# Two-block conditioned encoder with attention, spatial gating and routed experts

A Trainium2 kernel in Tile, and a series of changes to it. Each change is traced through the code, then its result is given.

The kernel runs two blocks over 256 tokens of width 1024: layer 0 mixes tokens by attention, layer 1 by a spatial gating unit, and each is followed by sixteen routed experts taken in eight pairs. Conditioning comes from 48 `wada` tiles, all but layer 0's first eight consumed in order by `ada` through the list `ada_wait`; most are reduced on the vector engine into columns of `modc[l]`, and those in `ON_PE` are accumulated on the tensor engine and folded in by `ada_close`. Weights and large activations share the 18 slots of tag "w8", medium tiles the 8 slots of "w4", and PSUM is cut into four single banks ("b") and two double banks ("s"). The projections outside the experts split their operands into high and low parts and add three products. The code asks for `tc.manual_schedule()`, and the dependencies recorded on each tile order the engines and release its slot after the last reader.

## The inputs

The reference program's inputs, by name, type and shape:

~~~text
x: float32 [1, 256, 1024]
c: float32 [1, 1024]
norm_mix: float32 [2, 1024]
norm_ffn: float32 [2, 1024]
w_ada: float32 [2, 1024, 6144]
b_ada: float32 [2, 6144]
a_w_qkv: float32 [1, 1024, 2880]
a_w_o: float32 [1, 960, 1024]
b_w_in: float32 [1, 1024, 4096]
b_v_gain: float32 [1, 2048]
b_w_s: float32 [1, 8, 128, 128]
b_b_s: float32 [1, 8, 128]
b_w_o: float32 [1, 2048, 1024]
r_w_group: float32 [2, 1024, 4]
r_b_group: float32 [2, 4]
r_w_expert: float32 [2, 4, 1024, 4]
r_b_expert: float32 [2, 4, 4]
e_w_gate: float32 [2, 16, 1024, 256]
e_w_up: float32 [2, 16, 1024, 256]
e_w_down: float32 [2, 16, 256, 1024]
final_norm: float32 [1024]
~~~

## The kernel

This version passes the check below. Parts that the changes do not touch are left out, as marked.

~~~python
from contextlib import ExitStack
import concourse.bass as bass
import concourse.tile as tile
from concourse import mybir
from concourse._compat import with_exitstack
F32 = mybir.dt.float32
F32R = mybir.dt.float32r
BF16 = mybir.dt.bfloat16
I32 = mybir.dt.int32
U32 = mybir.dt.uint32
AF = mybir.ActivationFunctionType
OP = mybir.AluOpType
AX = mybir.AxisListType
PSUM = bass.MemoryType.PSUM
P = 128
D = 1024
T = 256
DC = D // P
NB = T // P
NH = 15
HD = 64
NE = 16
CAP = 32
SL = 2 * CAP
NEG = -1e30
EPS = 1e-6
W8, W4, K1 = 18, 8, 8
W2 = 8
F_Y = (3, 1)
RG = 1
I_LN = 1
W3 = 2
A_B = ((4, 0, 0, 0), (0, 0, 0, 0))
A_C = (1, 3, 5, 6)
A_G = ((0, 3), (1, 1), (2, 1), (3, 1))
A_J = (1, 2, 3, 4, 5, 6, 7)
A_V, A_S, A_O = (2, 3, 4, 5), (0, 1, 1, 1, 1, 1, 1, 1, 1, 0, 0, 1, 1), (0, 0, 0, 1, 1, 0, 0, 0)
A_L = (0, 1, 0, 0, 0, 0, 0, 0)
A_E = ((2, 1, 1, 0, 0, 0, 0, 0), (0, 0, 0, 0, 0, 0, 0, 0))
ON_PE = (tuple(range(12, 20)), tuple(range(0, 4)))
C_ID, C_IOTA, C_I16, C_G16, C_COS, C_SIN, C_FOLD, C_N = 0, 128, 160, 176, 192, 208, 224, 256
K_B, K_NORM, K_VG, K_C, K_S, K_N = 0, 96, 128, 144, 152, 160
@with_exitstack
def encoder(ctx: ExitStack, tc: tile.TileContext, a: dict, out: bass.AP, dbg=None):
    nc = tc.nc
    ctx.enter_context(tc.manual_schedule())
    const = ctx.enter_context(tc.tile_pool(name="const", bufs=1))
    w8 = ctx.enter_context(tc.tile_pool(name="w8", bufs=W8))
    w4 = ctx.enter_context(tc.tile_pool(name="w4", bufs=W4))
    k1 = ctx.enter_context(tc.tile_pool(name="k1", bufs=K1))
    sm = ctx.enter_context(tc.tile_pool(name="sm", bufs=3))
    ps = ctx.enter_context(tc.tile_pool(name="ps", bufs=1, space=PSUM))
    def big(name, shape=(P, 2048), dt=F32):
        return w8.tile(list(shape), dt, name=name, tag="w8")
    def mid(name, shape=(P, D), dt=F32):
        return w4.tile(list(shape), dt, name=name, tag="w4")
    def small(name, shape=(P, T), dt=F32):
        return k1.tile(list(shape), dt, name=name, tag="k1")
    def warm(n):
        p = bank("warm")
        for _ in range(n):
            mm(p, zeros.to_broadcast([P, P]), zeros.to_broadcast([P, 512]), start=True, stop=True)
    def load(name, src, shape=(P, 2048)):
        t = big(name, shape)
        nc.sync.dma_start(t, src)
        return t
    def bank(name, shape=(P, 512)):
        return ps.tile(list(shape), F32, name=name, tag="b", bufs=4)
    def bank2(name, shape=(P, 1024)):
        return ps.tile(list(shape), F32, name=name, tag="s", bufs=2)
    mm = nc.tensor.matmul
    V, S, G = nc.vector, nc.scalar, nc.gpsimd
    def rows(src, n):
        return bass.AP(tensor=src.tensor, offset=src.offset, ap=[[0, P], [1, n]])
    X = [const.tile([P, D], F32, name=f"X{b}") for b in range(NB)]
    cact = const.tile([P, D], F32, name="cact")
    cz = const.tile([P, DC, 37], F32, name="cz")
    G.memset(cz, 0.0)
    cst = const.tile([P, C_N], F32, name="cst")
    cols = const.tile([P, K_N], F32, name="cols")
    nc.sync.dma_start(cols, a["cols"])
    nc.sync.dma_start(cst, a["cst"][:, 0:C_N])
    trif = small("trif", (P, P))
# ... lines 84 to 86 left out
    rb = const.tile([P, 48], F32, name="rb")
    ident = cst[:, C_ID:C_ID + P]
    iota = cst[:, C_IOTA:C_IOTA + CAP]
    junk = const.tile([P, 512], BF16, name="junk")
    nhalf = const.tile([P, 1], F32, name="nhalf")
    G.memset(nhalf, -0.5)
    tri = const.tile([P, P], BF16, name="tri")
    G.tensor_copy(tri, trif)
    ones = const.tile([P, 1], BF16, name="ones")
    G.memset(ones, 1.0)
    zeros = const.tile([P, 1], BF16, name="zeros")
    G.memset(zeros, 0.0)
    sg = [const.tile([P, NB, 2, SL], F32, name=f"sg{i}") for i in range(2)]
    for t in sg:
        G.memset(t, 0.0)
    sx = const.tile([P, NB, 2, SL], F32R, name="sx")
    G.memset(sx.bitcast(F32), 0.0)
    modc = [const.tile([P, 48], F32, name=f"modc{l}") for l in range(2)]
    GS = {}
# ... lines 106 to 108 left out
    def ada_cols(l, i):
        if i < 8 and l:
            return (2 * i, 2 * i + 1)
        if i < 8:
            return (i, 8 + i)
        if i < 12:
            return (16 + 2 * (i - 8), 17 + 2 * (i - 8))
        if i < 20:
            return (24 + i - 12, 32 + i - 12)
        return (40 + 2 * (i - 20), 41 + 2 * (i - 20))
    def gains(l, f, j0, j1):
        if (l, f) not in GS:
            GS[l, f] = (const.tile([P, DC], F32, name=f"G{l}{f}"), const.tile([P, DC], F32, name=f"B{l}{f}"))
        g, b = GS[l, f]
        sh, sc = (24, 32) if f else (0, 8)
        kb = K_B + 48 * l
        kn = K_NORM + 16 * l + 8 * f
        for j in [slice(j0, j1)]:
            o = lambda base: slice(base + j0, base + j1)
            V.tensor_tensor(g[:, j], modc[l][:, o(sc)], cols[:, o(kb + sc)], op=OP.add)
            V.scalar_tensor_tensor(g[:, j], g[:, j], 1.0, cols[:, o(kn)], op0=OP.add, op1=OP.mult)
            V.tensor_tensor(b[:, j], modc[l][:, o(sh)], cols[:, o(kb + sh)], op=OP.add)
    gcol = {}
    def gate_col(l, f):
        ada_upto(24 * l + (24 if f else 12))
        c0 = 40 if f else 16
        gcol[l, f] = sm.tile([P, DC], F32, name="gcol")
        V.tensor_tensor(gcol[l, f], modc[l][:, c0:c0 + 8], cols[:, K_B + 48 * l + c0:K_B + 48 * l + c0 + 8], op=OP.add)
    def row_gate(l, f):
        if (l, f) not in gcol:
            gate_col(l, f)
        g = mid("gt")
        row_of(g, gcol[l, f])
        gt[l, f] = g
    def row_of(out, col):
        for h in range(2):
            p = bank("pgt", (P, 4, P))
            for j in range(4):
                nc.tensor.transpose(p[:, j, :], col[:, 4 * h + j:4 * h + j + 1].to_broadcast([P, P]), ident)
            S.activation(out[:, h * 512:(h + 1) * 512], p.rearrange("p a b -> p (a b)"), AF.Copy)
    ada_wait = []
    def ada_load(n):
        for _ in range(n):
            l, i = divmod(ada_next[0], 24)
            ada_next[0] += 1
            ada_wait.append((l, i, load("wada", a["w_ada"][l, i])))
    def ada(n, ahead=0):
        for _ in range(n):
            if not ada_wait:
                ada_load(1)
            l, i, w = ada_wait.pop(0)
            if i in ON_PE[l]:
                ada_mm(l, i, w)
            else:
                ada_tile(l, i, w)
                if i == 19 or (l, i) == (1, 7):
                    gains(l, int(i == 19), 0, 8)
        ahead = min(ahead, 24 - ada_next[0] + len(ada_wait))
        if ahead > len(ada_wait):
            ada_load(ahead - len(ada_wait))
    acc, rows_done = {}, []
    def ada_mm(l, i, w):
# ... lines 171 to 177 left out
               stop=(i == i1), skip_group_check=True)
        if i == i1:
            t = mid("arow", (P, 512))
            S.activation(t, acc[l], AF.Copy)
            rows_done.append((l, i0 // 2, (i1 + 1 - i0) // 2, t))
    def ada_close():
        while rows_done:
            l, r0, n, t = rows_done.pop(0)
            p = bank("pcol", (P, 4, n))
            for q in range(4):
                mm(p[:, q, :], t[:, q * P:(q + 1) * P], cst[:, C_FOLD:C_FOLD + n], start=True, stop=True)
            V.tensor_copy(modc[l][:, 4 * r0:4 * (r0 + n)].rearrange("p (r q) -> p q r", q=4), p)
            if l == 0:
                gains(l, 1, 0, 8)
    def ada_tile(l, i, w):
        for h, c in enumerate(ada_cols(l, i)):
            V.scalar_tensor_tensor(w[:, h * D:(h + 1) * D], w[:, h * D:(h + 1) * D], 1.0, cact, op0=OP.mult, op1=OP.mult,
                                   accum_out=modc[l][:, c:c + 1])
    def ada_upto(n):
        while ada_next[0] - len(ada_wait) < n:
            ada(1)
        ada_close()
    def square(src, n, ss):
        S.activation(junk, src[:, n * 512:(n + 1) * 512], AF.Square, scale=1.0 / 32.0,
                     accum_out=ss[:, n:n + 1])
    def rstd(ss):
        V.scalar_tensor_tensor(ss[:, 2:3], ss[:, 0:1], EPS, ss[:, 1:2], op0=OP.add, op1=OP.add)
        r = sm.tile([P, 1], F32, name="rstd")
        G.tensor_tensor(r, ss[:, 2:3], nhalf, op=OP.pow)
        return r
    def sums():
        return [sm.tile([P, 3], F32, name="ss") for b in range(NB)]
    def turn_x(xT, b, h, eng):
        p = bank("ptr", (P, 4, P))
        for j in range(4):
            nc.tensor.transpose(p[:, j, :], X[b][:, (4 * h + j) * P:(4 * h + j + 1) * P], ident)
        o = xT[:, 4 * h:4 * h + 4, b * P:(b + 1) * P]
        if eng is S:
            S.activation(o, p, AF.Copy)
        else:
            eng.tensor_copy(o, p)
    def turn_all(squares=True):
        xT = big("xT", (P, DC, T))
        for h in range(2):
            for b in range(NB):
                turn_x(xT, b, h, V if h == squares else S)
                if squares and h == 0:
                    square(X[b], 1, fin[b])
        return xT, [rstd(fin[b]) for b in range(NB)]
    def row_scale(rs):
        p = bank("prs", (P, T))
        for b in range(NB):
            nc.tensor.transpose(p[:, b * P:(b + 1) * P], rs[b].to_broadcast([P, P]), ident)
        r = small("rsr")
        V.tensor_copy(r, p)
        return r
    def natural(x):
        return x.rearrange("p (m r) -> p r m", r=2)
    def parity(x):
        return x.rearrange("p (r m) -> p r m", r=2)
    def modulate(l, j, xT, rsr, hx, w, n, done=None):
        g, bb = GS[l, 0]
        t = small("hj")
        if l:
            V.scalar_tensor_tensor(t, xT[:, j, :], g[:, j:j + 1], rsr, op0=OP.mult, op1=OP.mult)
        else:
            V.scalar_tensor_tensor(parity(t), natural(xT[:, j, :]), g[:, j:j + 1], natural(rsr), op0=OP.mult,
                                   op1=OP.mult)
        fresh = not done
        if fresh:
            done = mid("whi", dt=F32R), mid("wlo", dt=F32R)
            S.activation(done[0][:, :n], w, AF.Copy)
        S.activation(hx[0][:, j, :], t, AF.Identity, bias=bb[:, j:j + 1])
        V.scalar_tensor_tensor(hx[1][:, j, :], t, bb[:, j:j + 1], hx[0][:, j, :].bitcast(F32), op0=OP.add,
                               op1=OP.subtract)
        if fresh:
            V.tensor_tensor(done[1][:, :n], w, done[0][:, :n].bitcast(F32), op=OP.subtract)
        return [done]
    def split(w, n, m=P):
        hi, lo = mid("whi", dt=F32R), mid("wlo", dt=F32R)
        S.activation(hi[:m, :n], w, AF.Copy)
        V.tensor_tensor(lo[:m, :n], w, hi[:m, :n].bitcast(F32), op=OP.subtract)
        return hi, lo
    def residual(y, g, b, n):
        sl = slice(n * 512, (n + 1) * 512)
        t = mid("rt", (P, 512))
        V.tensor_tensor(t, y[:, sl], g[:, sl], op=OP.mult)
        V.tensor_tensor(X[b][:, sl], X[b][:, sl], t, op=OP.add)
        if (b, n) == (0, 0):
            fin[:] = sums()
        if n == 0:
            square(X[b], n, fin[b])
    RT = {}
    def router_load(l):
        RT[l] = small("wr", (P, DC, 32))
        nc.sync.dma_start(RT[l], a["w_r"][l])
    def router_prep(l):
        ada_upto(24 * l + 20)
        g, bb = GS[l, 1]
        wr = RT[l]
        wg = const.tile([P, DC, 32], F32, name="wg", tag="wg", bufs=1)
        V.tensor_tensor(wg, wr, g[:, :, None].to_broadcast([P, DC, 32]), op=OP.mult)
        p = bank("plb", (P, 24))
        for k in range(DC):
            mm(p, bb[:, k:k + 1].to_broadcast([P, P]), wr[:, k, 0:24], start=(k == 0), stop=(k == 7))
        lb = sm.tile([P, 24], F32, name="lb", bufs=1)
        V.tensor_tensor(lb, p, rb[:, 24 * l:24 * l + 24], op=OP.add)
        RT[l] = (wg, lb)
    def three(x, w):
        return ((x[0], w[0]), (x[1], w[0]), (x[0], w[1]))
    WTS = {}
    def weights(l, p, part):
        w = WTS.setdefault((l, p), {})
        if part not in w and p < 8:
            w[part] = True
            if part < 2:
                for e in range(2):
                    w[e, part] = load("wgu", a["e_gu"][l, 2 * p + e, part])
            else:
                for e in range(2):
                    w[2, e] = load("wdn", a["e_dn"][l, 2 * p + e], (P, 2, D))
    def attention():
        csil = sm.tile([P, DC], F32, name="csil", bufs=1)
# ... lines 301 to 319 left out
        def acc(b, n):
            return pq[b, n][:, :480] if n < 2 else pk[b][:, (n - 2) * 512:(n - 2) * 512 + 480]
        def project(o, j, w):
            for b in range(NB):
                for i, (x_, w_) in enumerate(three(hx, w)):
                    for n in range(2):
                        mm(o(b, n), x_[:, j, b * P:(b + 1) * P], w_[:, n * 480:(n + 1) * 480],
                           start=(j == 0 and i == 0), stop=(j == 7 and i == 2))
# ... lines 328 to 341 left out
        QK = [big("QK", (P, 30, HD)) for b in range(NB)]
# ... lines 343 to 351 left out
        VV = big("VV", (P, NB, 960))
        QT = [big("QT", (P, 8, T)) for _ in range(2)]
        def rope(b):
            r1, r2 = QK[b][:, :, 0:8], QK[b][:, :, 8:16]
            cos = cst[:, None, C_COS + 8 * b:C_COS + 8 * b + 8].to_broadcast([P, 30, 8])
            sin = cst[:, None, C_SIN + 8 * b:C_SIN + 8 * b + 8].to_broadcast([P, 30, 8])
            t = mid("rope", (P, 4, 30, 8))
            V.tensor_tensor(t[:, 0], r1, cos, op=OP.mult)
            V.tensor_tensor(t[:, 1], r2, sin, op=OP.mult)
            V.tensor_tensor(t[:, 2], r2, cos, op=OP.mult)
            V.tensor_tensor(t[:, 3], r1, sin, op=OP.mult)
            V.tensor_tensor(r1, t[:, 0], t[:, 1], op=OP.subtract)
            V.tensor_tensor(r2, t[:, 2], t[:, 3], op=OP.add)
        def turn_qk(b, u):
            p = bank2("pT", (P, 8, P))
            for c in range(8):
                w = P if c < 7 else HD
                src = QK[b].rearrange("p h d -> p (h d)")[:, u * 960 + c * P:u * 960 + c * P + w]
                nc.tensor.transpose(p[:w, c, :], src, ident)
            sl = slice(b * P, (b + 1) * P)
            S.activation(QT[u][:, 0:7, sl], p[:, 0:7, :], AF.Copy)
            V.tensor_copy(QT[u][:HD, 7, sl], p[:HD, 7, :])
        pav, PT, prob, tot = {}, {}, {}, {}
        mask = []
        def score(s):
            h, qb = divmod(s, 2)
            p = bank2("pS")
            own = slice(qb * P, (qb + 1) * P)
            for g, (c0, keys) in enumerate(((128, slice(0, T)), (512, own), (384, own))):
                i = 3 * h + g
                r = slice((i % 2) * HD, (i % 2) * HD + HD)
                mm(p[:, c0:c0 + keys.stop - keys.start], QT[0][r, i // 2, own], QT[1][r, i // 2, keys],
                   start=True, stop=True)
            return p
        def soften(s, p):
            e = mid("prob", (P, 512))
            mn = sm.tile([P, 1], F32, name="mn")
            V.tensor_tensor_reduce(e, p[:, 128:640], mask[0][:, s % 2, :], -0.125, -NEG, OP.add, OP.min, mn)
            tot[s] = sm.tile([P, 1], F32, name="tot")
            S.activation(e, e, AF.Exp, bias=mn, scale=-1.0, accum_out=tot[s])
            prob[s] = e
        def normalise(s):
            ri = sm.tile([P, 1], F32, name="ri")
            V.reciprocal(ri, tot.pop(s))
            V.tensor_scalar_mul(prob[s], prob[s], ri)
        def turn(s):
            h, qb = divmod(s, 2)
            if qb == 0:
                PT[h] = PT[h - 1] if h % 2 else big("PT", (P, 2, 4, T))
            e = prob.pop(s)
            p = bank("pP", (P, 4, P))
            for c in range(4):
                nc.tensor.transpose(p[:, c, :], e[:, c * P:(c + 1) * P], ident)
            S.activation(PT[h][:, h % 2, :, qb * P:(qb + 1) * P], p, AF.Copy)
# ... lines 406 to 426 left out
        for j in range(DC):
# ... lines 428 to 430 left out
                if j == 5:
                    mask.append(load("mask", a["mask"], (P, NB, 512)))
                vs[j + 1] = split(wv[(j + 1) // 2 * 2][:, (j + 1) % 2, :], 960)
            else:
                soften(0, score(0))
            project(lambda b, n: pv[b, n][:, :480], j, vs.pop(j))
            if j < 2:
                rope(j)
            elif 3 <= j < 7:
                turn_qk((j - 3) % 2, (j - 3) // 2)
            if j in A_V:
                ada(1)
            if j == 5:
                S.activation(sm.tile([P, 1], F32, name="tot"), nhalf, AF.Exp)
            if j == 7:
                gate_col(0, 0)
                ada(0, 3)
        router_load(0)
        nc.sync.dma_start(rb, rows(a["rb"], 48))
        for b in range(NB):
            for n in range(2):
                o = VV[:, b, n * 480:(n + 1) * 480]
                if n:
                    V.tensor_copy(o, pv[b, n][:, :480])
                else:
                    S.activation(o, pv[b, n][:, :480], AF.Copy)
        ox = (big("ohi", (P, 8, T), F32R), big("olo", (P, 8, T), F32R))
        wo = {}
        def load_wo(i):
            if i < 3:
                wo[i] = load("wo", a["w_o"][2 * i * P:(2 * i + 2) * P, :].rearrange("(k p) d -> p k d", p=P), (P, 2, D))
            else:
                wo[i] = big("wo", (P, 2, D))
                nc.sync.dma_start(wo[i][:, 0, :], a["w_o"][6 * P:7 * P, :])
                nc.sync.dma_start(wo[i][:HD, 1, :], a["w_o"][7 * P:7 * P + HD, :])
        def split_wo(c):
            m = P if c < 7 else HD
            return split(wo[c // 2][:m, c % 2, :], D, m)
        y, ws = [], {}
        def project_out(c):
            m = P if c < 7 else HD
            for d in (c, c + 1, c + 2):
                if d < 8 and d not in ws:
                    if d % 2 == 0 and d // 2 not in wo:
                        load_wo(d // 2)
                    ws[d] = split_wo(d)
            if c < 6:
                for b in range(NB):
                    proj_out(y, b, ox, ws[c], c, m, c == 0, False)
        for s in range(1, 13):
            if s < 10:
                p = score(s)
            if A_S[s]:
                ada(1, 3)
            if 2 <= s < 12:
                turn(s - 2)
            if 1 <= s < 11:
                normalise(s - 1)
            if s < 10:
                soften(s, p)
            if s >= 4 and s % 2 == 0:
                values((s - 4) // 2)
            if s in (6, 8):
                load_wo(s // 2 - 3)
            if s == 8:
                ws[0] = split_wo(0)
            if s == 9:
                ada_close()
            if s >= 10:
                if s == 10:
                    y += [bank2("y") for b in range(NB)]
                project_out(s - 10)
        for c in range(3, 8):
            project_out(c)
            ada(A_O[c], 3 if c < 7 else 0)
            if c == 4:
                row_gate(0, 0)
                weights(0, 0, 0)
                weights(0, 0, 1)
            if c == 6:
                router_prep(0)
                weights(0, 0, 2)
            if c == 7:
                weights(0, 1, 0)
                weights(0, 1, 1)
                ada_load(4)
        for n in range(2):
            for b in range(NB):
                for c in (6, 7):
                    proj_out(y, b, ox, ws[c], c, P if c < 7 else HD, False, c == 7, (n,))
                residual(y[b], gt[0, 0], b, n)
    def proj_out(y, b, x, w, c, m, first, last, ns=(0, 1)):
        for i, (x_, w_) in enumerate(three(x, w)):
            for n in ns:
                mm(y[b][:, n * 512:(n + 1) * 512], x_[:m, c, b * P:(b + 1) * P], w_[:m, n * 512:(n + 1) * 512],
                   start=(first and i == 0), stop=(last and i == 2))
    IN, INS = {}, {}
    def in_load(j):
        if j not in IN:
            IN[j] = load("win", a["w_in"][j])
    def in_split(j, u):
        if (j, u) not in INS:
            INS[j, u] = split(IN[j][:, u * D:(u + 1) * D], D)
        return INS[j, u]
    def gating():
# ... lines 536 to 541 left out
        def acc(b, n):
            return pq[b, n] if n < 2 else pk[b][:, (n - 2) * 512:(n - 1) * 512]
        win, ws = {}, {}
        def fetch_load(t):
            if t < 8 and t not in win:
                win[t] = load("win", a["w_in"][8 + t])
        def fetch(i):
            if i < 16:
                t = i // 2
                fetch_load(t)
                ws[i] = split(win[t][:, (i % 2) * D:(i % 2 + 1) * D], D)
        wo, wos = {}, {}
        def fetch_o(c):
            if c < 16:
                if c % 2 == 0:
                    wo[c // 2] = load("bwo", a["b_wo"][c // 2], (P, 2, D))
                wos[c] = split(wo[c // 2][:, c % 2, :], D)
        for j in range(DC):
# ... lines 560 to 565 left out
            if j in A_J:
                ada(1)
            wj = modulate(1, j, xT, rsr, hx, IN[j][:, 0:D], D, INS.get((j, 0)))
            wj.append(in_split(j, 1))
            for u in range(2):
                for b in range(NB):
                    for i, (x_, w_) in enumerate(three(hx, wj[u])):
                        for n in range(2):
                            mm(acc(b, 2 * u + n), x_[:, j, b * P:(b + 1) * P], w_[:, n * 512:(n + 1) * 512],
                               start=(j == 0 and i == 0), stop=(j == 7 and i == 2))
        vv = [big("vv") for b in range(NB)]
        gx = ([big("ghi", (P, 8, T), F32R) for _ in range(2)], [big("glo", (P, 8, T), F32R) for _ in range(2)])
        st = [sm.tile([P, 4, 6], F32, name="bst") for b in range(NB)]
# ... lines 579 to 581 left out
            for b in range(NB):
                S.activation(vv[b][:, n * 512:(n + 1) * 512], acc(b, n), AF.Gelu)
                V.bn_stats(st[b][:, n, :], vv[b][:, n * 512:(n + 1) * 512])
        def layer_norm():
            mv = [sm.tile([P, 2], F32, name="bmv") for b in range(NB)]
            r = [sm.tile([P, 2], F32, name="lrs") for b in range(NB)]
            for b in range(NB):
                V.bn_aggr(mv[b], st[b].rearrange("p a b -> p (a b)"))
                V.tensor_scalar_add(r[b][:, 0:1], mv[b][:, 1:2], EPS)
                G.tensor_tensor(r[b][:, 1:2], r[b][:, 0:1], nhalf, op=OP.pow)
            for b in range(NB):
                V.tensor_scalar(vv[b], vv[b], mv[b][:, 0:1], r[b][:, 1:2], op0=OP.subtract, op1=OP.mult)
        ada(1)
        wb = big("wb", (P, 2, 8, P))
        wsb, bsb = wb[:, 0], wb[:, 1]
        nc.sync.dma_start(wsb, a["w_s"])
        row_of(bsb.rearrange("p a b -> p (a b)"), cols[:, K_S:K_S + 8])
        uT = {}
        held = []
        def gate_split():
            while held:
                c, tf = held.pop(0)
                hi = gx[0][c // 8][:, c % 8, :]
                S.activation(hi, tf, AF.Copy)
                V.tensor_tensor(gx[1][c // 8][:, c % 8, :], tf, hi.bitcast(F32), op=OP.subtract)
        def gate_chunk(c):
            gate_split()
            p = bank("pvs", (P, T))
            for b in range(NB):
                mm(p[:, b * P:(b + 1) * P], vv[b][:, c * P:(c + 1) * P], wsb[:, c // 2, :], start=True, stop=True)
            t = small("gch", (P, NB, P))
            V.scalar_tensor_tensor(t, p.rearrange("p (b q) -> p b q", b=NB), cols[:, K_VG + c:K_VG + c + 1],
                                   bsb[:, c // 2:c // 2 + 1, :].to_broadcast([P, NB, P]), op0=OP.mult, op1=OP.add)
            tf = t.rearrange("p b q -> p (b q)")
            V.tensor_tensor(tf, tf, uT[c // 4][:, c % 4, :], op=OP.mult)
            held.append((c, tf))
        for n in range(4):
            pu = [bank("pu", (P, 2, T)) for _ in range(2)]
            for q in range(4):
# ... lines 621 to 624 left out
                if i >= 14:
                    fetch_o(i - 14)
                w = ws.pop(i)
                for k in range(2):
                    kc = 2 * q + k
                    for f in range(4):
                        for u, (x_, w_) in enumerate(three(hx, w)):
                            mm(pu[f // 2][:, f % 2, :], w_[:, k * 512 + f * P:k * 512 + (f + 1) * P], x_[:, kc, :],
                               start=(kc == 0 and u == 0 and f % 2 == 0), stop=(kc == 7 and u == 2),
                               skip_group_check=True)
                if n > 0:
                    gate_chunk(4 * (n - 1) + q)
                if (n, q) in A_G:
                    ada(1)
            uT[n] = mid("uT", (P, 4, T))
            for u in range(2):
                S.activation(uT[n][:, 2 * u:2 * u + 2, :], pu[u], AF.Gelu)
        y = [bank2("y") for b in range(NB)]
        for c in range(16):
            fetch_o(c + 2)
            if c in (0, 2, 3, 4):
                gate_chunk(12 if c == 0 else 11 + c)
            elif c in (1, 5):
                gate_split()
            xg = (gx[0][c // 8], gx[1][c // 8])
            for b in range(NB):
                if c < 14:
                    proj_out(y, b, xg, wos[c], c % 8, P, c == 0, False)
            if c in A_C:
                ada(min(1, 48 + len(ada_wait) - ada_next[0]))
            if c == 9:
                row_gate(1, 0)
            if c == 8:
                router_load(1)
# ... lines 659 to 667 left out
    def experts(l):
# ... lines 669 to 682 left out
        def low(b):
            V.scalar_tensor_tensor(xlo[:, b, :], X[b], rs[b], xhi[:, b, :].bitcast(F32), op0=OP.mult,
                                   op1=OP.subtract)
        pt = bank("plt", (P, NB, 32))
        L = sm.tile([P, NB, 24], F32, name="L", bufs=1)
        for b in range(NB):
            mm(pt[:, b, :], lt[:, b * P:(b + 1) * P], cst[:, C_FOLD:C_FOLD + 32], start=True, stop=True)
        ada(A_B[l][0])
        if l == 0:
            ada_load(3)
        y = [bank2("y") for b in range(NB)]
        fills = [(b, n) for b in range(NB) for n in range(2)]
        def fill(k):
            for _ in range(k):
                b, n = fills.pop(0)
                sl = slice(n * 512, (n + 1) * 512)
                if l:
                    mm(y[b][:, sl], ident, X[b][:, sl], start=True, stop=False, skip_group_check=True)
                else:
                    mm(y[b][:, sl], zeros.to_broadcast([P, P]), zeros.to_broadcast([P, 512]), start=True, stop=False,
                       skip_group_check=True)
        def gate_at(i):
            if RG == i:
                row_gate(l, 1)
# ... lines 707 to 711 left out
        m8 = sm.tile([P, 2, NB, 8], F32, name="m8", bufs=1)
        i8 = sm.tile([P, 2, NB, 8], U32, name="i8", bufs=1)
# ... lines 714 to 719 left out
        ls = sm.tile([P, NB, NE], F32, name="ls", bufs=1)
# ... lines 721 to 726 left out
        oh = sm.tile([P, 2, NB, NE], F32, name="oh", bufs=1)
        for k in range(2):
            V.tensor_tensor(oh[:, k], i16, i8[:, 1, :, k:k + 1].to_broadcast([P, NB, NE]), op=OP.is_equal)
        a16 = sm.tile([P, NB, NE], BF16, name="a16", bufs=1)
        V.tensor_tensor(a16, oh[:, 0], oh[:, 1], op=OP.add)
        pr = bank("pr", (P, NB, NE))
        for b in range(NB):
# ... lines 734 to 744 left out
        rk = sm.tile([P, NB, NE], F32, name="rk", bufs=1)
        V.tensor_tensor(rk, pr, a16, op=OP.mult)
        sel = mid("sel", (P, NB, NE, CAP), F32R)
        for h in range(2):
            for b in range(NB):
                es = slice(8 * h, 8 * h + 8)
                V.tensor_tensor(sel[:, b, es, :], iota[:, None, :].to_broadcast([P, 8, CAP]),
                                rk[:, b, es, None].to_broadcast([P, 8, CAP]), op=OP.is_equal)
            if h == 0:
                low(1)
        mb = sm.tile([P, NB, 8], F32, name="mb", bufs=1)
        V.tensor_reduce(mb, pc.rearrange("p b (q e) -> p b q e", e=2), axis=AX.X, op=OP.max)
        def weigh(p):
            t = sg[p % 2]
            es = slice(2 * p, 2 * p + 2)
            for b in range(NB):
                G.tensor_tensor(t[:, b, :, b * CAP:(b + 1) * CAP], sel[:, b, es, :].bitcast(F32),
                                gf[:, b, es, None].to_broadcast([P, 2, CAP]), op=OP.mult)
            return t
        xeT, pgu = {}, {}
        def gather(o, d0, d1):
            pg = {}
            for d in range(d0, d1):
                if d % 4 == 0:
                    xeT[o, d // 4] = big("xeT", (P, 4, 8, SL))
                pg[d] = bank("pg", (P, 8, SL))
            for xi, b, x_ in ((0, 0, xhi), (0, 1, xhi), (1, 0, xlo), (1, 1, xlo)):
                for d in range(d0, d1):
                    mm(pg[d][:, :, b * CAP:(b + 1) * CAP], x_[:, b, d * P:(d + 1) * P],
                       sel[:, b, 8 * o:8 * o + 8, :], start=(b == 0 and xi == 0), stop=(xi == 1),
                       skip_group_check=True)
            for d in range(d0, d1):
                t = xeT[o, d // 4][:, d % 4]
                if d % 2:
                    S.activation(t, pg[d], AF.Identity, bias=bb[:, d:d + 1], scale=g[:, d:d + 1])
                else:
                    V.tensor_scalar(t, pg[d], g[:, d:d + 1], bb[:, d:d + 1], op0=OP.mult, op1=OP.add)
        def gate_up(p, o, x, between=None):
            n = 512 // len(o)
            for i, t in enumerate(o):
                for k in range(DC):
                    if between and k == 7:
                        between()
                    for e in range(2):
                        c = (k % 4) * 512 + i * n
                        mm(t[e * SL:(e + 1) * SL, 0:n], x(k, e), WTS[l, p][e, k // 4][:, c:c + n],
                           start=(k == 0), stop=(k == 7), skip_group_check=True)
        def slots(src, t=None):
            t = bank("pst", (P, T)) if t is None else t[:, 0:T]
            for b in range(NB):
                nc.tensor.transpose(t[:, b * P:(b + 1) * P], src[:, b].rearrange("p e c -> p (e c)"), ident)
            gs_ = sm.tile([P, 1], F32, name="gs", bufs=4)
            S.activation(junk[:, :T], t, AF.Copy, accum_out=gs_)
            st = small("ST", dt=F32R)
            V.tensor_scalar(st, t, 0.0, None, op0=OP.is_gt)
            return gs_, st
        def activate(gate, up, gs_):
            s = small("silu")
            S.activation(s, gate, AF.Silu)
            V.scalar_tensor_tensor(s, up, gs_, s, op0=OP.mult, op1=OP.mult)
            return s
        def turn(s, t=None):
            t = bank("pat", (P, 2, P)) if t is None else t[:, 0:T].rearrange("p (f q) -> p f q", f=2)
            for f in range(2):
                nc.tensor.transpose(t[:, f, :], s[:, f * P:(f + 1) * P], ident)
            o = small("atT", (P, 2, P))
            V.tensor_copy(o, t)
            return o
        def down(p, at, ts=(None, None), Y=None, last=False):
            hi, lo, w = Y or (mid("yhi", dt=F32R), mid("ylo", dt=F32R), mid("yw"))
            for n in range(2):
                t = bank("pd") if ts[n] is None else ts[n]
                for f in range(2):
                    for e in range(2):
# ... lines 819 to 822 left out
                V.tensor_tensor(w[:, sl], t, gt[l, 1][:, sl], op=OP.mult)
                if not last or n == 0:
                    S.activation(hi[:, sl], w[:, sl], AF.Copy)
                if not last:
                    V.tensor_tensor(lo[:, sl], w[:, sl], hi[:, sl].bitcast(F32), op=OP.subtract)
            if last:
                sl = slice(0, 512)
                V.tensor_tensor(lo[:, sl], w[:, sl], hi[:, sl].bitcast(F32), op=OP.subtract)
            return hi, lo, w
        def scatter(st, Y, first, last, bs=(0, 1), ns=(0, 1)):
            for b in bs:
                for xi in range(2):
                    for n in ns:
                        mm(y[b][:, n * 512:(n + 1) * 512], st[:, b * P:(b + 1) * P],
                           Y[xi][:, n * 512:(n + 1) * 512], start=(first and xi == 0),
                           stop=(last and xi == 1), skip_group_check=True)
        def extra(p):
            v = nc.values_load(nx[0:1, p:p + 1], min_val=0, max_val=3)
            with tc.If(v > 0):
                rx = sm.tile([P, NB, 2], F32, name="rx", bufs=1)
                V.tensor_copy(rx, rk[:, :, 2 * p:2 * p + 2])
                with tc.For_i(0, v, 1):
# ... lines 845 to 855 left out
                    for n in range(2):
                        t = tx[n]
                        for b in range(NB):
                            for xi, x_ in enumerate((xhi, xlo)):
                                mm(t, sxf[:, b, :], x_[:, b, n * 512:(n + 1) * 512], start=(b == 0 and xi == 0),
                                   stop=(b == 1 and xi == 1))
                        if n:
                            V.tensor_copy(xr[:, n * 512:(n + 1) * 512], t)
                        else:
                            S.activation(xr[:, n * 512:(n + 1) * 512], t, AF.Copy)
                    Y = mid("yhi", dt=F32R), mid("ylo", dt=F32R), mid("yw")
                    xe = Y[2].rearrange("p (d s) -> p d s", d=DC)
                    for h in range(2):
# ... lines 869 to 871 left out
                        for j in range(4):
                            d = 4 * h + j
                            if h:
                                V.tensor_scalar(xe[:, d, :], t[:, j, :], g[:, d:d + 1], bb[:, d:d + 1],
                                                op0=OP.mult, op1=OP.add)
                            else:
                                S.activation(xe[:, d, :], t[:, j, :], AF.Identity, bias=bb[:, d:d + 1],
                                             scale=g[:, d:d + 1])
                    gs_, st = slots(gx, tx[1])
                    gate_up(p, (tx[2], tx[0]), lambda k, e: xe[:, k, e * SL:(e + 1) * SL])
                    Y = down(p, turn(activate(tx[2][:, 0:T], tx[0][:, 0:T], gs_), tx[1]), (tx[0], tx[2]), Y)
                    for n in range(2):
# ... lines 884 to 889 left out
        for d in range(0, 8, 2):
            gather(0, d, d + 2)
        mc = sm.tile([P, 2, 8], F32, name="mc", bufs=1)
        V.tensor_tensor(mc[:, 0, :], mb[:, 0, :], mb[:, 1, :], op=OP.max)
        nx = sm.tile([P, 8], I32, name="nx", bufs=1)
        V.tensor_scalar(mc[:, 1, :], mc[:, 0, :], CAP + 0.5, None, op0=OP.is_gt)
        V.scalar_tensor_tensor(mc[:, 1, :], mc[:, 0, :], 2 * CAP + 0.5, mc[:, 1, :], op0=OP.is_gt, op1=OP.add)
        V.scalar_tensor_tensor(nx, mc[:, 0, :], 3 * CAP + 0.5, mc[:, 1, :], op0=OP.is_gt, op1=OP.add)
        z = sm.tile([P, NB, 5], F32, name="z", bufs=1)
        V.tensor_tensor(z[:, :, 0:4], L[:, :, 0:4], m8[:, 0, :, 0:1].to_broadcast([P, NB, 4]), op=OP.subtract)
        V.tensor_tensor(z[:, :, 4:5], m8[:, 1, :, 1:2], m8[:, 1, :, 0:1], op=OP.subtract)
        S.activation(z, z, AF.Exp)
        dn = sm.tile([P, 2, NB], F32, name="dn", bufs=1)
        V.tensor_reduce(dn[:, 0, :], z[:, :, 0:4], axis=AX.X, op=OP.add)
        V.tensor_scalar_add(dn[:, 1, :], z[:, :, 4], 1.0)
        V.reciprocal(dn, dn)
        V.tensor_tensor(dn[:, 0, :], dn[:, 0, :], dn[:, 1, :], op=OP.mult)
        V.tensor_tensor(dn[:, 1, :], dn[:, 0, :], z[:, :, 4], op=OP.mult)
        for k in range(2):
            V.tensor_tensor(oh[:, k], oh[:, k], dn[:, k, :, None].to_broadcast([P, NB, NE]), op=OP.mult)
        gf = sm.tile([P, NB, NE], F32, name="gate", bufs=1)
        V.tensor_tensor(gf, oh[:, 0], oh[:, 1], op=OP.add)
        nxt = None
        sgn = weigh(0)
        ada(A_B[l][3])
        prev = None
        for p in range(8):
            if p:
                ada(A_E[l][p])
                if l == 0:
                    ada_load(A_L[p])
                first = None
            else:
                def first():
                    nonlocal nxt
                    ada(A_E[l][0] // 2)
                    nxt = slots(sgn)
                    ada(A_E[l][0] // 2)
            pgu[p] = bank("pgu")
            gate_up(p, [pgu[p]], lambda k, e: xeT[p // 4, k // 4][:, k % 4, 2 * (p % 4) + e, :], first)
            weights(l, p + 1, 2)
            if p == 0:
                sgn = weigh(1)
            gs_, st = nxt
            if p > 3:
                weights(l, p + 2, 0)
            if l == 1 and p == 7:
                FN.append(load("fn", rows(a["fn"], D), (P, D)))
            extra(p)
            weights(l, p + 2, 0)
            weights(l, p + 2, 1)
            act = activate(pgu[p][:, 0:T], pgu[p][:, T:2 * T], gs_)
            if p == 0:
                gather(1, 0, 2)
            if p + 1 < 8:
                nxt = slots(sgn)
                if p + 2 < 8:
                    sgn = weigh(p + 2)
            if 0 < p < 4:
                gather(1, 2 * p, 2 * p + 2)
            if prev:
                scatter(*prev, False, False, (0,))
            at = turn(act)
            if prev:
                scatter(*prev, False, False, (1,))
            prev = (st, down(p, at, last=p == 7))
        if l == 0:
            in_load(0)
            ada_load(1)
            in_split(0, 0)
        st, Y = prev
# ... lines 961 to 967 left out
    def refresh(y):
        fin[:] = sums()
        for b in range(NB):
            for n in range(2):
                sl = slice(n * 512, (n + 1) * 512)
                V.tensor_tensor(X[b][:, sl], y[b][:, sl], X[b][:, sl], op=OP.add)
                square(X[b], n, fin[b])
    def store(y):
# ... lines 976 to 980 left out
        r = [sm.tile([P, 1], F32, name="rstd") for b in range(NB)]
        for b in range(NB):
            V.tensor_scalar_add(ss[b][:, 1:2], ss[b][:, 0:1], EPS)
            G.tensor_tensor(r[b], ss[b][:, 1:2], nhalf, op=OP.pow)
            V.tensor_tensor(z[:, b, :], y[b], FN[0], op=OP.mult)
        for b in range(NB):
# ... lines 987 to 1001 left out
def _layout(np, i):
    f = lambda n: np.asarray(i[n])
    ada = f("w_ada").transpose(0, 2, 1).reshape(2, 6, DC, P, D)
    tiles = []
    for s in (0, 3):
        tiles.append(np.stack([ada[:, s], ada[:, s + 1]], axis=3))
        if s == 0:
            tiles[0][1, 4:8] = ada[1, 1].reshape(4, 2, P, D).transpose(0, 2, 1, 3)
# ... lines 1010 to 1058 left out
def kernel(**inputs):
    import numpy as np
    import concourse.bacc as bacc
    from concourse.bass_utils import run_bass_kernel_spmd
    arrays = _layout(np, inputs)
    nc = bacc.Bacc("TRN2", target_bir_lowering=False, num_devices=1)
    a = {n: nc.dram_tensor(n, v.shape, F32, kind="ExternalInput").ap() for n, v in arrays.items()}
    out = nc.dram_tensor("out", (T, D), F32, kind="ExternalOutput").ap()
    with tile.TileContext(nc) as tc:
        encoder(tc, a, out)
    r = run_bass_kernel_spmd(nc, [arrays], core_ids=[0])
    return r.results[0]["out"].reshape(1, T, D)
~~~

## The check

Each version is built for the chip and then run in the instruction-level simulator with its race detector on. The run must end, and the outputs must be finite and agree with the reference within bounds. A version can fail by a data race (a PSUM bank conflict among them), a semaphore race, a deadlock, NaN or inf, wrong values, a read of memory that it has not written, or a refusal by the build. The simulator fills memory that was never written with NaN and refuses most reads of bytes that still belong to an earlier tile. Tile gives a tile its slot at its first write; tiles of one tag take their slots in the order in which the code first writes them, while other ready work may be reordered; a deadlock over slots is found when the kernel is built.

## Change 1, to the kernel above

~~~diff
--- before.py
+++ after.py
@@ -36,7 +36,7 @@
 A_J = (1, 2, 3, 4, 5, 6, 7)
 A_V, A_S, A_O = (2, 3, 4, 5), (0, 1, 1, 1, 1, 1, 1, 1, 1, 0, 0, 1, 1), (0, 0, 0, 1, 1, 0, 0, 0)
 A_L = (0, 1, 0, 0, 0, 0, 0, 0)
-A_E = ((2, 1, 1, 0, 0, 0, 0, 0), (0, 0, 0, 0, 0, 0, 0, 0))
+A_E = ((1, 2, 1, 0, 0, 0, 0, 0), (0, 0, 0, 0, 0, 0, 0, 0))
 ON_PE = (tuple(range(12, 20)), tuple(range(0, 4)))
 C_ID, C_IOTA, C_I16, C_G16, C_COS, C_SIN, C_FOLD, C_N = 0, 128, 160, 176, 192, 208, 224, 256
 K_B, K_NORM, K_VG, K_C, K_S, K_N = 0, 96, 128, 144, 152, 160
@@ -922,9 +922,8 @@
             else:
                 def first():
                     nonlocal nxt
-                    ada(A_E[l][0] // 2)
                     nxt = slots(sgn)
-                    ada(A_E[l][0] // 2)
+                    ada(A_E[l][0])
             pgu[p] = bank("pgu")
             gate_up(p, [pgu[p]], lambda k, e: xeT[p // 4, k // 4][:, k % 4, 2 * (p % 4) + e, :], first)
             weights(l, p + 1, 2)
~~~

In the first layer's expert loop, this change makes `first()` call `slots(sgn)` before a single `ada` step and moves the other step to `p == 1`. Two things are to be checked: whether every "w8" tile first written during `p == 0` gets a slot while one more `wada` tile stays held, and whether `ada_wait` still delivers layer 1's tiles so that `modc[1]` is complete before `gains(1, 0)`.

When the layer 0 loop starts, `ada_load(3)` has left three `wada` tiles. With `wgu` of pairs 0 and 1 (8), `wdn` of pair 0 (2), `xeT[0, 0]` and `xeT[0, 1]` (2), and `xhi` and `xlo`, each the size of a `big` tile (2), 17 of 18 "w8" slots are held. `first()` now consumes one `wada`, so two stay. `gate_up`, here and again inside `extra(0)`, frees pair 0's four `wgu`; `weights` adds two `wdn` and four `wgu`: 2 + 4 + 8 + 2 + 2 = 18.

`gather(1, 0, 2)` next writes `xeT[1, 0]`, a nineteenth tile, from the vector engine for `d == 0` and the scalar engine for `d == 1`. Both `wada` are read by `ada` at `p == 1`, behind that vector write under `tc.manual_schedule()`. Pair 0's `wdn` waits for `turn`, whose `V.tensor_copy` is also behind it. Pairs 1 and 2, the old `xeT`, `xhi` and `xlo` have later readers still.

The order in `ada_wait` is intact: `p == 1` would take (1, 5) and (1, 6), and `p == 2` (1, 7) with `gains(1, 0)`. No slot comes free to let `p == 1` begin.

Verdict: it deadlocks.

Result: the version deadlocked.

~~~text
DeadlockException: Deadlock detected!
Tile xeT_1698 (needed by I-1710, InstActivation from kernel.py::779) is waiting for a slot of tag 'w8' of pool 'w8' (bufs=18); all of that tag's slots are held by wada_1381, wada_1383, wdn_1248, wdn_1250, wdn_1546, wdn_1548, wgu_1252, wgu_1254, wgu_1256, wgu_1258, wgu_1687, wgu_1689, wgu_1691, wgu_1693, xeT_1448, xeT_1473, xhi_1351, xlo_1352.
If the tiles on a line above must be live at the same time, raise bufs= for their tag or give some of them another tag.
  line 1066, in kernel: with tile.TileContext(nc) as tc:
~~~

## Change 2, to the kernel above

~~~diff
--- before.py
+++ after.py
@@ -128,17 +128,13 @@
             V.tensor_tensor(g[:, j], modc[l][:, o(sc)], cols[:, o(kb + sc)], op=OP.add)
             V.scalar_tensor_tensor(g[:, j], g[:, j], 1.0, cols[:, o(kn)], op0=OP.add, op1=OP.mult)
             V.tensor_tensor(b[:, j], modc[l][:, o(sh)], cols[:, o(kb + sh)], op=OP.add)
-    gcol = {}
-    def gate_col(l, f):
+    def row_gate(l, f):
         ada_upto(24 * l + (24 if f else 12))
         c0 = 40 if f else 16
-        gcol[l, f] = sm.tile([P, DC], F32, name="gcol")
-        V.tensor_tensor(gcol[l, f], modc[l][:, c0:c0 + 8], cols[:, K_B + 48 * l + c0:K_B + 48 * l + c0 + 8], op=OP.add)
-    def row_gate(l, f):
-        if (l, f) not in gcol:
-            gate_col(l, f)
+        col = sm.tile([P, DC], F32, name="gcol")
+        V.tensor_tensor(col, modc[l][:, c0:c0 + 8], cols[:, K_B + 48 * l + c0:K_B + 48 * l + c0 + 8], op=OP.add)
         g = mid("gt")
-        row_of(g, gcol[l, f])
+        row_of(g, col)
         gt[l, f] = g
     def row_of(out, col):
         for h in range(2):
@@ -440,10 +436,7 @@
                 turn_qk((j - 3) % 2, (j - 3) // 2)
             if j in A_V:
                 ada(1)
-            if j == 5:
-                S.activation(sm.tile([P, 1], F32, name="tot"), nhalf, AF.Exp)
             if j == 7:
-                gate_col(0, 0)
                 ada(0, 3)
         router_load(0)
         nc.sync.dma_start(rb, rows(a["rb"], 48))
~~~

This change folds `gate_col` into `row_gate`, so the layer 0 gate column is formed at `c == 4` of the output projection, and removes an early dummy `Exp`. Two things are to be checked: whether columns 16 to 23 of `modc[0]` are complete when `row_gate(0, 0)` reads them, and whether the "tot" tiles, now one fewer, keep each sum until `normalise` reads it.

Columns 16 to 23 of `modc[0]` come from tiles 8 to 11, which `ON_PE[0]` excludes, so `ada_tile` writes them on the vector engine. `row_gate(0, 0)` begins with `ada_upto(12)`, whose loop runs `ada` until twelve tiles are consumed, and only then forms `col`. Between their writing and `c == 4`, `ada_close` writes columns 24 to 39 and tiles 20 to 23 write 40 to 47, so nothing overwrites them. The tracked dependency on `modc[0]` supplies the wait between the vector instructions. The eight transposes of `row_of` read `col` at once, and `gt[0, 0]` is first read in `residual`, after the loop over `c`.

The "tot" tag has three slots in `sm`. `soften(s)` writes `tot[s]`, and `normalise(s)` reads it one trip later, ahead of that trip's `soften`, so the next sum is written behind the read and reuse of a slot lies three tiles away. The removed tile had no reader. Its `Exp` held no data either: the Trainium skill, "ScalarE: Activation LUTs", states that a compiler pass puts a table load before every activation that needs one.

Verdict: it passes the check.

Result: the version passed the check.

## Change 3, on top of change 2

~~~diff
--- before.py
+++ after.py
@@ -30,11 +30,12 @@
 RG = 1
 I_LN = 1
 W3 = 2
+QA = 1
 A_B = ((4, 0, 0, 0), (0, 0, 0, 0))
-A_C = (1, 3, 5, 6)
-A_G = ((0, 3), (1, 1), (2, 1), (3, 1))
+A_C = (1, 4, 6)
+A_G = (1, 2, 1, 1, 1)
 A_J = (1, 2, 3, 4, 5, 6, 7)
-A_V, A_S, A_O = (2, 3, 4, 5), (0, 1, 1, 1, 1, 1, 1, 1, 1, 0, 0, 1, 1), (0, 0, 0, 1, 1, 0, 0, 0)
+A_V, A_S, A_O = (3, 4, 6, 7), (0, 1, 1, 1, 1, 1, 1, 1, 1, 0, 0, 1, 1), (0, 0, 0, 1, 1, 0, 0, 0)
 A_L = (0, 1, 0, 0, 0, 0, 0, 0)
 A_E = ((2, 1, 1, 0, 0, 0, 0, 0), (0, 0, 0, 0, 0, 0, 0, 0))
 ON_PE = (tuple(range(12, 20)), tuple(range(0, 4)))
@@ -584,7 +585,7 @@
                 G.tensor_tensor(r[b][:, 1:2], r[b][:, 0:1], nhalf, op=OP.pow)
             for b in range(NB):
                 V.tensor_scalar(vv[b], vv[b], mv[b][:, 0:1], r[b][:, 1:2], op0=OP.subtract, op1=OP.mult)
-        ada(1)
+        ada(A_G[0])
         wb = big("wb", (P, 2, 8, P))
         wsb, bsb = wb[:, 0], wb[:, 1]
         nc.sync.dma_start(wsb, a["w_s"])
@@ -627,7 +628,7 @@
                                skip_group_check=True)
                 if n > 0:
                     gate_chunk(4 * (n - 1) + q)
-                if (n, q) in A_G:
+                if A_G[1 + n] > q // 2 and q % 2 == QA:
                     ada(1)
             uT[n] = mid("uT", (P, 4, T))
             for u in range(2):
@@ -772,12 +773,10 @@
                     S.activation(t, pg[d], AF.Identity, bias=bb[:, d:d + 1], scale=g[:, d:d + 1])
                 else:
                     V.tensor_scalar(t, pg[d], g[:, d:d + 1], bb[:, d:d + 1], op0=OP.mult, op1=OP.add)
-        def gate_up(p, o, x, between=None):
+        def gate_up(p, o, x):
             n = 512 // len(o)
             for i, t in enumerate(o):
                 for k in range(DC):
-                    if between and k == 7:
-                        between()
                     for e in range(2):
                         c = (k % 4) * 512 + i * n
                         mm(t[e * SL:(e + 1) * SL, 0:n], x(k, e), WTS[l, p][e, k // 4][:, c:c + n],
@@ -907,21 +906,14 @@
         ada(A_B[l][3])
         prev = None
         for p in range(8):
-            if p:
-                ada(A_E[l][p])
-                if l == 0:
-                    ada_load(A_L[p])
-                first = None
-            else:
-                def first():
-                    nonlocal nxt
-                    ada(A_E[l][0] // 2)
-                    nxt = slots(sgn)
-                    ada(A_E[l][0] // 2)
+            ada(A_E[l][p])
+            if l == 0:
+                ada_load(A_L[p])
             pgu[p] = bank("pgu")
-            gate_up(p, [pgu[p]], lambda k, e: xeT[p // 4, k // 4][:, k % 4, 2 * (p % 4) + e, :], first)
+            gate_up(p, [pgu[p]], lambda k, e: xeT[p // 4, k // 4][:, k % 4, 2 * (p % 4) + e, :])
             weights(l, p + 1, 2)
             if p == 0:
+                nxt = slots(sgn)
                 sgn = weigh(1)
             gs_, st = nxt
             if p > 3:
@@ -932,13 +924,11 @@
             weights(l, p + 2, 0)
             weights(l, p + 2, 1)
             act = activate(pgu[p][:, 0:T], pgu[p][:, T:2 * T], gs_)
-            if p == 0:
-                gather(1, 0, 2)
             if p + 1 < 8:
                 nxt = slots(sgn)
                 if p + 2 < 8:
                     sgn = weigh(p + 2)
-            if 0 < p < 4:
+            if p < 4:
                 gather(1, 2 * p, 2 * p + 2)
             if prev:
                 scatter(*prev, False, False, (0,))
~~~

This change respaces the `ada` steps in attention and gating, calls `slots` after `gate_up` instead of inside it, and issues `gather(1, 0, 2)` after the next `slots`. Two things are to be checked: whether the four "b" banks are freed in time for `pgu`, `pst` and `pg` in their new order, and whether the new counts complete `modc[1]` before its gains and gates are read.

At `p == 0`, outside `extra(0)`, the tensor engine fills, in code order, `pgu[0]`, the first `pst`, the second `pst`, `pg[0]` and `pg[1]`, then `pat` and two `pd`. The first `pst` is read inside `slots`, ahead of `extra(0)` and of `activate`, which reads `pgu[0]`; `activate` stands ahead of the second `pst`'s readers, and those ahead of the two copies out of `pg`. All three streams follow the order of the code, so each release depends on earlier work only, and `pgu[0]`, `pst`, `pg[0]` and `pg[1]` open together make four. `nxt` is set before `gs_, st = nxt`. `ada(2)` ahead of `gate_up` leaves one `wada`, so `xeT[1, 0]` takes the eighteenth "w8" slot.

Layer 1's tiles 0 to 3 go through `ada(A_B[l][0])` and 4 to 7 through `A_E[0]`, 2 + 1 + 1, where (1, 7) runs `gains(1, 0)`. Gating adds 7 from `A_J`, 1 from `A_G[0]`, 2 + 1 + 1 + 1 at odd `q`, and 3 from `A_C`: 16, completing 24. The twelfth of these, at `n == 2`, is tile 19 and runs `gains(1, 1)`. `row_gate(1, 0)` at `c == 9` needs tiles only through 11. `A_V` still makes four steps, and each respaced `ada(1)` loads at most one tile and consumes one, so none leaves another `wada` held.

Verdict: it passes the check.

Result: the version passed the check.

## Change 4, on top of change 3

~~~diff
--- before.py
+++ after.py
@@ -184,8 +184,7 @@
             for q in range(4):
                 mm(p[:, q, :], t[:, q * P:(q + 1) * P], cst[:, C_FOLD:C_FOLD + n], start=True, stop=True)
             V.tensor_copy(modc[l][:, 4 * r0:4 * (r0 + n)].rearrange("p (r q) -> p q r", q=4), p)
-            if l == 0:
-                gains(l, 1, 0, 8)
+            gains(l, 0 if r0 == 0 else 1, 0, 8)
     def ada_tile(l, i, w):
         for h, c in enumerate(ada_cols(l, i)):
             V.scalar_tensor_tensor(w[:, h * D:(h + 1) * D], w[:, h * D:(h + 1) * D], 1.0, cact, op0=OP.mult, op1=OP.mult,
@@ -488,8 +487,6 @@
                 load_wo(s // 2 - 3)
             if s == 8:
                 ws[0] = split_wo(0)
-            if s == 9:
-                ada_close()
             if s >= 10:
                 if s == 10:
                     y += [bank2("y") for b in range(NB)]
@@ -497,6 +494,8 @@
         for c in range(3, 8):
             project_out(c)
             ada(A_O[c], 3 if c < 7 else 0)
+            if c == 3:
+                ada_close()
             if c == 4:
                 row_gate(0, 0)
                 weights(0, 0, 0)
~~~

This change makes `ada_close` call `gains` for both layers, choosing the norm from `r0`, and moves the layer 0 close from `s == 9` to `c == 3`. Two things are to be checked: whether the "w4" tiles written meanwhile get slots while `arow` is held longer, and whether every `modc[l]` column that `gains` reads has been written at each `ada_close`.

Layer 0's `arow` is written at `s == 8` and now held until `c == 3`. At `s == 10`, `turn(8)` has released its `prob`; `arow`, `prob[9]` and the pairs `ws[0]`, `ws[1]`, `ws[2]` make 1 + 1 + 6 = 8, the "w4" limit. Later trips hold `arow` and three pairs, 7, because `proj_out` frees one pair per `c`. That close writes columns 24 to 39, exactly what `gains(0, 1)` reads.

Layer 1's PE tiles are 0 to 3, consumed by `ada(A_B[l][0])` in `experts(0)`, and their row group has `r0` 0. The first `down` at `p == 0` reads `gt[0, 1]`, so `row_gate(0, 1)` has run by then, and its `ada_upto(24)` calls `ada_close`. That close fills columns 0 to 7 of `modc[1]` and now calls `gains(1, 0)`, which reads columns 8 to 15. Tiles 4 to 7 write those, and (1, 6) and (1, 7) are consumed only at `p == 1` and `p == 2`. Columns 12 to 15 are therefore read unwritten.

A chip would not be harmed: (1, 7) still runs `gains(1, 0)`, which rewrites both gain tiles before `modulate` reads them. The simulator refuses the read.

Verdict: it reads memory that it has not written, or goes out of bounds.

Result: the version read memory that it had not written, or went out of bounds.

~~~text
RuntimeError: Attempt to read data for sbuf tensor modc1_105 (id: 23) accessed memory that's uninitialized
~~~

## Change 5, to the kernel above

~~~diff
--- before.py
+++ after.py
@@ -922,9 +922,8 @@
             else:
                 def first():
                     nonlocal nxt
-                    ada(A_E[l][0] // 2)
                     nxt = slots(sgn)
-                    ada(A_E[l][0] // 2)
+                    ada(A_E[l][0])
             pgu[p] = bank("pgu")
             gate_up(p, [pgu[p]], lambda k, e: xeT[p // 4, k // 4][:, k % 4, 2 * (p % 4) + e, :], first)
             weights(l, p + 1, 2)
~~~

This change makes `first()` call `slots(sgn)` before both `ada` steps, where one step used to precede it and one follow it. Two things are to be checked: whether the vector engine's wait for the `pst` transposes depends on nothing that the two later `ada` steps must release, and whether `ada(A_E[l][0])` consumes the same number of tiles as the two halved calls in both layers.

`V.tensor_scalar(st, t, 0.0, None, op0=OP.is_gt)` waits for two transposes. They read `ident` and the tile that `weigh(0)` fills on gpsimd, write one "b" bank, and stand behind the `k` 0 to 6 matmuls of `gate_up`. Those matmuls read pair 0's `wgu`, loaded during attention, and `xeT[0, ...]`, written by `gather(0, ...)`. At this point 17 of 18 "w8" slots are held: 3 `wada`, 8 `wgu`, 2 `wdn`, 2 `xeT`, `xhi` and `xlo`. Nothing ahead of the transposes awaits a slot. The next claimants, pair 1's `wdn`, are loaded after `gate_up` and read by `down` at `p == 1`. The vector engine therefore passes its wait and runs both steps, leaving one `wada`. Later 1 + 4 + 8 + 2 + 2 = 17 are held, and `xeT[1, 0]` takes the eighteenth.

In layer 0 `A_E[0][0]` is 2, so the halved calls made 1 + 1 steps and `ada(2)` pops the same (1, 4) and (1, 5), leaving (1, 6) for `p == 1`. In layer 1 the entry is 0: the loop makes no trip either way, and `ahead`, at most 0, loads nothing.

Verdict: it passes the check.

Result: the version passed the check.
